# A change to a kernel

A Trainium2 kernel in raw Bass. Each change is traced through the code before it is run; then its result is given, and at the end why.

## The inputs

From the reference program:

~~~python
D_MODEL = 1024
BATCH = 1
SEQ = 256
DEPTH = 1
CHUNK = 64
N_LEFT_CHUNKS = 8
BAND = (N_LEFT_CHUNKS + 1) * CHUNK
D_MIX = D_MODEL
D_ATTN = D_MIX // 2
HEAD_DIM = 64
N_HEADS = D_ATTN // HEAD_DIM
D_POOL = D_MIX - D_ATTN
POOL_WINDOWS = (2, 4, 8, 16)
N_POOL_GROUPS = len(POOL_WINDOWS)
POOL_GROUP_DIM = D_POOL // N_POOL_GROUPS
REL_CLIP = 128
N_REL = 2 * REL_CLIP + 1
D_FF = 2816
D_IN = 3 * D_ATTN + D_POOL
EPS = 1e-6
NEG_INF = -1e30
DEPTH_2 = 2
N_MIXERS = 4
BLOCK_Q = 128
LN_EPS = 1e-5
RMS_EPS = 1e-6
DN_ALPHA = (2 * DEPTH_2) ** 0.25
DN_BETA = (8 * DEPTH_2) ** -0.25
ROPE_THETA = 500000.0
ROPE_FRACTION = 4
FOX_HEADS = 8
FOX_HEAD_DIM = D_MODEL // FOX_HEADS
DSA_HEADS = 8
DSA_HEAD_DIM = D_MODEL // DSA_HEADS
DSA_ROPE_DIM = DSA_HEAD_DIM // ROPE_FRACTION
DSA_NOPE_DIM = DSA_HEAD_DIM - DSA_ROPE_DIM
DSA_KV_RANK = 128
IDX_HEADS = 8
IDX_DIM = 64
IDX_ROPE_DIM = IDX_DIM // ROPE_FRACTION
TOPK_MAX = 256
RWKV_HEAD_DIM = 64
RWKV_HEADS = D_MODEL // RWKV_HEAD_DIM
def setup_inputs(seed=0):
    out = dict(first_inputs(seed))
    for name, value in second_inputs(seed + 1).items():
        if name != "x":
            out[name + "_2"] = value
    return out
def setup_inputs(seed=0):
    import zlib
    import numpy as np
    out = dict(_drawn_inputs(seed))
    spreads = {}
    factors = {'q_norm': 5.716, 'k_norm': 6.284, 'dsa_kv_norm_g_2': 8.0}
    for name, (base, spread) in spreads.items():
        noise = np.random.default_rng([zlib.crc32(name.encode()), seed]).standard_normal(out[name].shape)
        drawn = base * np.exp(spread * noise) if base else spread * noise
        out[name] = jnp.asarray(drawn.astype(out[name].dtype))
    for name, factor in factors.items():
        out[name] = (out[name] * factor).astype(out[name].dtype)
    return out
~~~

## The kernel

This version passes the check below. Parts that the changes do not touch are left out, as marked.

~~~python
from contextlib import ExitStack
import concourse.bass as bass
from concourse import mybir
F32 = mybir.dt.float32
F32R = mybir.dt.float32r
ALU = mybir.AluOpType
ACT = mybir.ActivationFunctionType
AX_X = mybir.AxisListType.X
P = 128
S = 256
NT = S // P
D = 1024
KD = D // P
# ... lines 14 to 20 left out
HALF = KD // 2
NG = FF // P
SLOT = 2048
# ... lines 24 to 29 left out
C_WIN = C_DN[0] + ND
C_WOUT = C_WIN + 8
C_GU[1] = C_WOUT + 4
C_DN[1] = C_GU[1] + NG
C_FG = C_DN[1] + ND
C_FQK = C_FG + 4
C_FV = C_FQK + 8
C_FO = C_FV + 4
C_DM = C_FO + 4
C_DQI = C_DM + 1
C_DQ = C_DQI + 2
C_DG = C_DQ + 4
C_DO = C_DG + 4
N_CHUNKS = C_DO + 4
DOWN, ROW = 4, 7
WF_LO = 32
# ... lines 46 to 52 stand in the diff
HI, DI, IROPE = 8, 64, 16
MISC = RANK + ROPE + DI + HI
MISC_KR, MISC_KI, MISC_WI = RANK, RANK + ROPE, RANK + ROPE + DI
# ... lines 56 to 61 stand in the diff
CS_MASK, CS_MASKM, CS_N = 0, 256, 512
PA_BIAS, PA_BAND, PA_PW, PA_N = 0, 2048, 2048 + 1536, 4096
PB_UK, PB_UV, PB_CA, PB_SA, PB_CI, PB_SI, PB_KVG, PB_LOADED = 0, 768, 1792, 1856, 1920, 1952, 1984, 2112
PB_FOX = 2368
PB_SB, PB_KVT, PB_KIT, PB_KI, PB_KV, PB_KR, PB_WI, PB_KVS = 2368, 2752, 3008, 3264, 3520, 3776, 4032, 4048
def build(nc, a, out):
    ctx = ExitStack()
    with ctx:
        def sb(name, shape, dt=F32):
            return ctx.enter_context(nc.sbuf_tensor(name, shape, dt))
        def sem(name):
            return ctx.enter_context(nc.semaphore(name))
        raw = sb("raw", [P, RING, SLOT])
        whi = sb("whi", [P, RING, SLOT], F32R)
        wlo = sb("wlo", [P, RING, SLOT], F32R)
        X = sb("X", [P, NT, D])
        XN = sb("XN", [P, NT, D])
        xt = sb("xt", [P, KD, 2, S], F32R)
        xth, xtl = xt[:, :, 0, :], xt[:, :, 1, :]
# ... lines 81 to 92 left out
        ps = ctx.enter_context(nc.psum_tensor("ps", [P, 8, BANK], F32))
# ... lines 94 to 111 left out
        def view(mem, at, n, shape=None, /, **kw):
            v = mem[:, at:at + n]
# ... lines 114 to 117 left out
        x_turned = view(work, 7700 - KD * S, KD * S, "p (k s) -> p k s", k=KD)
# ... lines 119 to 124 left out
        q1t = view(work, 0, 1024, "p (k s) -> p k s", k=4)
        k1t = view(work, 1024, 1024, "p (k s) -> p k s", k=4)
# ... lines 127 to 130 left out
        bias1 = view(par, PA_BIAS, 2048, "p (h k) -> p h k", h=H1)
# ... lines 132 to 153 left out
        qit = view(work, 1024, 1024, "p (k s) -> p k s", k=4)
# ... lines 155 to 164 left out
        kit = view(par, PB_KIT, 256)
# ... lines 166 to 184 left out
        raw_landed = [sem(f"raw_landed{i}") for i in range(RING)]
        x_landed, gain0_landed, gains_landed, eye_landed = [sem(f"x_landed{t}") for t in range(NT)], sem("gain0_landed"), sem("gains_landed"), sem("eye_landed")
        zeros_ready = sem("zeros_ready")
        sm_landed, xt_landed = sem("sm_landed"), [sem(f"xt_landed{i}") for i in range(len(PIECES))]
        part_landed, part_hi, part_lo = [sem(f"part_landed{i}") for i in range(N_PARTS + 1)], sem("part_hi"), sem("part_lo")
# ... lines 190 to 203 left out
        s_psum, neg_ready, exp_done, pt_psum, pt_ready, pv_psum = (
            [sem(f"{n}_{i}") for i in range(3)] for n in ("s_psum", "neg_ready", "exp_done", "pt_psum", "pt_ready", "pv_psum"))
# ... lines 206 to 224 left out
        idx_psum, relu_ready, isc_done, topk_order = sem("idx_psum"), sem("relu_ready"), sem("isc_done"), sem("topk_order")
# ... lines 226 to 228 left out
        SCALE1 = DH1 ** -0.5
        SCALE2 = DH2 ** -0.5
        SCALE3 = (ROPE + NOPE) ** -0.5
        WI_SCALE = DI ** -0.5 * HI ** -0.5
        block = ctx.enter_context(nc.Block())
        @block.sync
        def _(sp):
            def chunk(c, src):
                if c >= RING:
                    sp.wait_ge(lo_ready, c - RING + 1)
                n = src.shape[-1]
                sp.dma_start(raw[:, c % RING, 0:n], src).then_inc(raw_landed[c % RING], 16)
            def gate_up(f, blocks):
                with sp.Fori(*blocks) as j:
                    for i in range(4):
# ... lines 244 to 256 stand in the diff
            chunk(3, a["gu0"][3])
            for t in range(NT):
                sp.dma_start(X[:, t, :], a["x"][:, t, :]).then_inc(x_landed[t], 16)
            sp.dma_start(eye[:, :], a["eye"]).then_inc(eye_landed, 16)
            gate_up(0, (1, 3))
            sp.dma_start(cst[:, :], a["cst"]).then_inc(cst_landed, 16)
            sp.dma_start(par[:, :], a["par1"]).then_inc(par_landed, 16)
            sp.dma_start(wf[:, :], a["wf"]).then_inc(wf_landed, 16)
            gate_up(0, (3, 5))
            for i in range(20, NG):
                chunk(C_GU[0] + i, a["gu0"][i])
            for i in range(ND):
                chunk(C_DN[0] + i, a["dn0"][i])
            for i in range(8):
                chunk(C_WIN + i, a["win"][i])
# ... lines 272 to 275 left out
            sp.dma_start(gains[:, 0, :], a["gains"][0]).then_inc(gain0_landed, 16)
# ... lines 277 to 281 left out
            sp.wait_ge(resid_done, 8)
            sp.dma_start(par[:, 0:PB_LOADED], a["par2"]).then_inc(par2_landed, 16)
# ... lines 284 to 292 left out
            sp.wait_ge(neg_ready[1], 2 * H2)
            for i in range(1, 4):
                sp.dma_start(gains[:, i, :], a["gains"][i]).then_inc(gains_landed, 16)
            sp.wait_ge(x2_ready, 2)
            sp.dma_start(gains[:, 0, :], a["gains"][4]).then_inc(gain4_landed, 16)
# ... lines 298 to 305 left out
            for n in (1, 0, 2, 3):
                t, half = n // 2, slice(n % 2 * BANK, (n % 2 + 1) * BANK)
                if n:
                    sp.wait_ge(y_by_dve, n)
                else:
                    sp.wait_ge(y_by_pool, 1)
                sp.dma_start(out[t * P:(t + 1) * P, half], X[:, t, half]).then_inc(y_stored, 16)
            sp.wait_ge(y_stored, 16 * 2 * NT)
        @block.tensor
        def _(pe):
# ... lines 316 to 319 left out
            def both_halves(bank, wh, wl, k, first, last):
                x = xt[:, k, :, :].rearrange("p a s -> p (a s)")
# ... lines 322 to 327 left out
            def tile_sums(bank, wh, wl, u, ks, middle=None):
                w = [slice(k * S + u * P, k * S + (u + 1) * P) for k in ks]
                def high(i):
                    x = xt[:, ks[i], :, :].rearrange("p a s -> p (a s)")
                    return pe.matmul(ps[:, bank, :], wh[:, w[i]], x, start=ks[i] == 0, stop=ks[i] == KD - 1)
                high(0)
                for i, k in enumerate(ks):
# ... lines 335 to 340 left out
            def pair_sums(banks, wh, wl):
                def high(u, k):
                    x = xt[:, k, :, :].rearrange("p a s -> p (a s)")
# ... lines 344 to 369 left out
            def by_tokens(c, k0, kn, cols, banks, first, last, ready=None, end=None):
                wh, wl = take(c)
                def product(k, t):
                    return three(ps[:, banks[t], 0:cols],
                                 xth[:, k0 + k, t * P:(t + 1) * P], xtl[:, k0 + k, t * P:(t + 1) * P],
                                 wh[:, k * cols:(k + 1) * cols], wl[:, k * cols:(k + 1) * cols],
# ... lines 376 to 418 left out
            def ffn(f, n):
                def gate_and_up(j, i):
# ... lines 421 to 438 left out
                    elif in_halves:
                        pe.wait_ge(part_lo, N_PARTS + 1)
# ... lines 441 to 445 left out
                    elif not static or j or f:
# ... lines 447 to 456 left out
                def first_pair():
                    for step, (c, i) in enumerate(STEPS):
                        k0, kn = PIECES[i]
                        whole = step < N_PARTS
                        def high(k, u):
                            x = xt[:, k, :, :].rearrange("p a s -> p (a s)")
                            return pe.matmul(ps[:, 2 * c + u, :], whi[:, c, k * S + u * P:k * S + (u + 1) * P], x, start=k == 0, stop=k == KD - 1)
                        input_ready(n, k0 + kn - 1)
                        if whole:
                            pe.wait_ge(part_hi, step + 1)
# ... lines 467 to 471 left out
                        if whole:
                            pe.wait_ge(part_lo, step + 1)
# ... lines 474 to 507 left out
                    if g < ND - 1:
                        for t in range(NT):
                            for nb in range(2):
                                m = down(g, t, nb)
                        m.then_inc(chunk_used, 1)
                r = 4 * (2 * f)
                down(ND - 1, 0, 0).then_inc(acc_part, 1)
                down(ND - 1, 1, 0).then_inc(acc_part, 1)
                down(ND - 1, 0, 1).then_inc(acc_part, 1)
                pe.wait_ge(resid_done, r + 2)
                turn_half(n + 1, 0)
                down(ND - 1, 1, 1).then_inc(chunk_used, 1)
            def turn_probs(i, h, bank):
                src = [probs1, probs2, probs3][i]
                pe.wait_ge(exp_done[i], 2 * h + 2)
                for b in range(3):
# ... lines 524 to 530 stand in the diff
                for half in range(2):
                    by_tokens(C_WIN + 2 * nb + half, half * HALF, HALF, BANK, [2 * nb, 2 * nb + 1], half == 0, half == 1,
                              ready=(lambda k: first_product(1, k)) if nb == 0 else None)
            for n, bank in enumerate((0, 6)):
                pe.wait_ge(qkn_ready, 2 * n + 2)
                for k in range(4):
                    for t in range(NT):
                        col = (k % 2) * S + t * P
                        m = pe.transpose(ps[:, bank + k // 2, col:col + P], qkn[:, n, t, k * P:(k + 1) * P], ident)
                    if k % 2:
                        m.then_inc(qk1_psum, 1)
            def u_step(k):
                wh, wl = take(C_WIN + 6 + k // HALF)
                for t in range(NT):
                    w = slice((k % HALF) * BANK, (k % HALF + 1) * BANK)
                    m = three(ps[:, 2 + t, :], xth[:, k, t * P:(t + 1) * P], xtl[:, k, t * P:(t + 1) * P], wh[:, w], wl[:, w], k == 0, k == KD - 1)
                if k % HALF == HALF - 1:
                    m.then_inc(chunk_used, 1)
            def scores1(pair):
                if pair == 0:
# ... lines 551 to 562 stand in the diff
                pt = [pt1, pt2, pt3][i]
                pe.wait_ge(pt_ready[i], h + 1)
                o = [ps[:, bank, c:c + n] for c in col]
                pe.matmul(o[0], pt[:, h % 2, 0:P], v[:, 0, h * n:(h + 1) * n], start=True, stop=True)
                pe.matmul(o[1], pt[:, h % 2, P:2 * P], v[:, 0, h * n:(h + 1) * n], start=True, stop=False)
                pe.matmul(o[1], pt[:, h % 2, 2 * P:3 * P], v[:, 1, h * n:(h + 1) * n], start=False, stop=True).then_inc(pv_psum[i], 1)
            def values1(pair):
                pe.wait_ge(pt_ready[0], 2 * pair + 2)
                if pair >= 2:
                    pe.wait_ge(a_done[0], pair - 1)
                heads = [(slice(DH1 * i, DH1 * (i + 1)), i, slice(DH1 * (2 * pair + i), DH1 * (2 * pair + i + 1))) for i in range(2)]
                for rows, i, d in heads:
                    pe.matmul(ps[rows, pair % 2, 0:S], v1[:, 0, d], pt1[:, i, 0:S], start=True, stop=False)
                for rows, i, d in heads:
                    m = pe.matmul(ps[rows, pair % 2, P:S], v1[:, 1, d], pt1[:, i, S:S + P], start=False, stop=True)
                m.then_inc(pv_psum[0], 1)
            def turn_rinv(pair):
                pe.wait_ge(rinv_spread, pair + 1)
                if pair >= 2:
                    pe.wait_ge(a_done[0], pair - 1)
                for t in range(NT):
                    m = pe.transpose(ps[:, pair % 2, S + t * P:S + (t + 1) * P], rinv_wide[:, pair % 2, t, :, :].rearrange("p h d -> p (h d)"), ident)
# ... lines 585 to 600 stand in the diff
                        o = ps[:, 2 + g // 2, (g % 2) * S:(g % 2) * S + S]
                        pe.matmul(o, u_sb[:, 0, g * P:(g + 1) * P], band[:, g, 0:S], start=True, stop=False)
# ... lines 603 to 609 stand in the diff
            def attention_out(nb, p):
                wh, wl = take(C_WOUT + nb)
                for k in (2 * p, 2 * p + 1):
                    w = slice(k * BANK, (k + 1) * BANK)
                    for t in range(NT):
                        m = three(ps[:, 4 + 2 * nb + t, :], a1h[:, k, t * P:(t + 1) * P], a1l[:, k, t * P:(t + 1) * P], wh[:, w], wl[:, w], k == 0, False)
                if p:
                    m.then_inc(chunk_used, 1)
            def turn_next():
                pe.wait_ge(resid_done, 6)
                turn_half(2, 0)
# ... lines 621 to 628 stand in the diff
                if g % 2:
                    m.then_inc(y_psum, 1)
            attention_out(1, 0)
            pe.wait_ge(at_lo, 2)
            attention_out(0, 1)
            attention_out(1, 1)
            pe.wait_ge(p_lo, 4)
            by_tokens(C_WOUT + 2, HALF, HALF, BANK, [4, 5], False, True, end=lambda: None)
            by_tokens(C_WOUT + 3, HALF, HALF, BANK, [6, 7], False, True, end=turn_next)
            ffn(1, 2)
            for nb in range(2):
                for half in range(2):
                    by_tokens(C_FG + 2 * nb + half, half * HALF, HALF, BANK, [2 * nb, 2 * nb + 1], half == 0, half == 1,
                              ready=(lambda k: first_product(3, k)) if nb == 0 else None)
                    if nb and not half:
                        rstd_to_row(2, 7)
                if nb == 0:
                    pe.wait_ge(small_lo, 2)
                    for i, x in enumerate((xth, xtl)):
# ... lines 648 to 659 left out
            def scores2(h):
                if h == 0:
                    pe.wait_ge(qk2_ready, 3 * H2)
                if h >= 2:
                    pe.wait_ge(neg_ready[1], 2 * (h - 1))
                for t in range(NT):
                    m = pe.matmul(ps[:, h % 2, COL[t]:COL[t] + KEYS[t]], q2t[:, h, t * P:(t + 1) * P], k2t[:, h, 0:KEYS[t]], start=True, stop=True)
# ... lines 667 to 689 left out
            for h in range(H2):
                if 2 <= h + 1 < H2:
                    scores2(h + 1)
                if h == H2 - 1:
                    turn_gated(1, gate2, 1)
                    values2(h - 1)
                    pe.wait_ge(neg_ready[1], 2 * H2)
# ... lines 697 to 715 left out
            def one_tile(c, k0, kn, cols, bank, t, first, last, middle=None):
                wh, wl = take(c)
                for k in range(kn):
                    if middle and k == kn // 2:
                        middle()
                    if c == C_DM and k % HALF == 0:
                        pe.wait_ge(y_lo, 2 * t + k // HALF + 1)
                    m = three(ps[:, bank, 0:cols], xth[:, k0 + k, t * P:(t + 1) * P], xtl[:, k0 + k, t * P:(t + 1) * P],
                              wh[:, k * cols:(k + 1) * cols], wl[:, k * cols:(k + 1) * cols], first and k == 0, last and k == kn - 1)
                if t == NT - 1:
                    m.then_inc(chunk_used, 1)
            for t in range(NT):
                one_tile(C_DM, 0, KD, MISC, t, t, True, True)
                one_tile(C_DQI, 0, HALF, BANK, 2 + t, t, True, False)
                if t == 0:
                    turn_y(1, 0)
# ... lines 732 to 745 stand in the diff
            pe.wait_ge(kv_ready, 2)
            pe.wait_ge(kr_ready, 2)
            for j, src in enumerate((ki2, kv)):
                for t in range(NT):
                    m = pe.transpose(ps[:, 0, j * S + t * P:j * S + (t + 1) * P], src[:, t, :], ident)
            m.then_inc(ktr_psum, 1)
            for t in range(NT):
                m = pe.transpose(ps[:, 1, t * P:(t + 1) * P], kr4[:, t, :], ident)
            m.then_inc(ktr_psum, 1)
            pe.wait_ge(qi_ready, 2)
            for k in range(4):
                for t in range(NT):
                    col = (k % 2) * S + t * P
                    m = pe.transpose(ps[:, 2 + k // 2, col:col + P], qi_sb[:, t, k * P:(k + 1) * P], ident)
                if k % 2:
                    m.then_inc(qit_psum, 1)
            queries(1)
# ... lines 763 to 774 stand in the diff
                pe.wait_ge(q_turned, 2 * nb + 2)
                for h in range(4 * nb, 4 * nb + 4):
                    for t in range(NT):
                        col = (h % 2) * S + t * P
                        m = pe.transpose(ps[:, (2 if nb == 0 else 4) + h // 2, col:col + P], q3n[:, t, h * P:(h + 1) * P], ident)
                    if h % 2:
                        m.then_inc(qt_psum, 1)
            pe.wait_ge(relu_ready, 2 * HI)
            turn_queries(0)
            by_tokens(C_DG, 0, HALF, BANK, [4, 5], True, False)
            turn_queries(1)
            by_tokens(C_DG + 1, HALF, HALF, BANK, [4, 5], False, True)
            for h in range(H3):
                if h == 4:
                    pe.wait_ge(q3_ready, 2)
# ... lines 790 to 806 left out
            def scores3(h):
# ... lines 808 to 811 left out
                if h >= 2:
                    pe.wait_ge(neg_ready[2], 2 * (h - 1))
                for t in range(NT):
                    m = pe.matmul(ps[:, h % 2, COL[t]:COL[t] + KEYS[t]], q3t[:, h, t * P:(t + 1) * P], k3t[:, h, 0:KEYS[t]], start=True, stop=True)
# ... lines 816 to 861 left out
            pe.wait_ge(neg_ready[2], 2 * H3)
# ... lines 863 to 868 left out
        def _(act):
            def hi(c):
# ... lines 871 to 873 left out
                act.wait_ge(raw_landed[c % RING], 16 * (c // RING + 1))
                if c >= RING:
                    act.wait_ge(chunk_used, c - RING + 1)
                act.activation(whi[:, c % RING, 0:n], raw[:, c % RING, 0:n], ACT.Copy).then_inc(hi_ready, 1)
# ... lines 878 to 890 left out
            def input_hi(n, k0, kn=HALF):
                for k in range(k0, k0 + kn):
                    if n == 0:
                        src = x_turned[:, k, :]
# ... lines 895 to 902 left out
            def ffn(f):
# ... lines 904 to 936 left out
                with act.Fori(1, 5) as j:
                    for i in range(4):
                        c = C_GU[f] + RING + i
                        cross(j, i)
                        act.wait_ge(raw_landed[c % RING], 16 * (c // RING + 1) + 16 * j)
                        act.wait_ge(chunk_used, c - RING + 1 + 4 * j)
                        act.activation(whi[:, c % RING, :], raw[:, c % RING, :], ACT.Copy).then_inc(hi_ready, 1)
# ... lines 944 to 958 left out
            def exps(i, h):
                buf = [probs1, probs2, probs3][i]
                for t in range(NT):
                    act.wait_ge(neg_ready[i], 2 * h + t + 1)
                    p = buf[:, h % 2, COL[t]:COL[t] + KEYS[t]]
                    act.activation(p, p, ACT.Exp, bias=nmax[:, h, t:t + 1], scale=-1.0, accum_out=sums[:, h, t:t + 1]).then_inc(exp_done[i], 1)
            def attn_hi(n, banks, k0, h=xth):
                for j, b in enumerate(banks):
                    act.wait_ge(at_psum, n + j - 1)
                    act.activation(h[:, k0 + 2 * j:k0 + 2 * j + 2, :], ps[:, b, :].rearrange("p (k s) -> p k s", k=2), ACT.Copy).then_inc(at_hi, 1)
            def spread_rinv(pair):
                act.wait_ge(rinv_ready[0], pair + 1)
                if pair >= 2:
                    act.wait_ge(rinv_turned, pair - 1)
                act.activation(rinv_wide[:, pair % 2, :, :, :], rinv[:, 2 * pair:2 * pair + 2, :].rearrange("p h t -> p t h").unsqueeze(3).broadcast_to([P, NT, 2, DH1]),
                               ACT.Copy).then_inc(rinv_spread, 1)
            def row_of_rinv(pair):
                act.wait_ge(rinv_turned, pair + 1)
                if pair >= 2:
                    act.wait_ge(a_done[0], pair - 1)
                act.activation(rinv_rows[:, pair % 2, :], ps[:, pair % 2, S:2 * S], ACT.Copy).then_inc(rinv_row, 1)
            def outputs_hi(half):
                act.wait_ge(a_done[0], 2 * half + 2)
                act.activation(a1h[:, 2 * half:2 * half + 2, :], attn1[:, 2 * half:2 * half + 2, :], ACT.Copy).then_inc(at_hi, 1)
            def part_high(c, cols, part):
# ... lines 984 to 991 stand in the diff
            for step, (c, i) in enumerate(STEPS):
                k, n = PIECES[i]
                if c == 0:
                    act.wait_ge(xt_landed[i], 16)
                    input_hi(0, k, n)
                part_high(c, slice(k * S, (k + n) * S), step if step < N_PARTS else None)
            part_high(2, slice(0, D), N_PARTS)
            part_high(2, slice(D, 2 * D), None)
            hi(3)
            ffn(0)
            enter(1, C_DN[0] + ND - 1 + RING)
            norm(1)
            act.wait_ge(rstd_ready, 2)
            for nb in range(3):
                hi(C_WIN + 2 * nb + RING)
# ... lines 1007 to 1015 left out
                if nb < 2:
                    hi(C_WIN + 2 * nb + 1 + RING)
            act.wait_ge(chunk_used, C_WIN + 6)
            for t in range(NT):
                act.activation(v1[:, t, :], ps[:, 4 + t, :], ACT.Copy, scale=rstd[:, t:t + 1]).then_inc(v1_ready, 1)
            for b in range(2):
                act.wait_ge(qk1_psum, 3 + b)
                act.activation(k1t[:, 2 * b:2 * b + 2, :].rearrange("p k s -> p (k s)"), ps[:, 6 + b, :], ACT.Copy,
                               scale=sm[:, SM_GK:SM_GK + 1]).then_inc(k1_ready, 1)
            hi(C_WIN + 5 + RING)
            for h in range(H1):
                exps(0, h)
                if h == 3:
                    hi(C_WIN + 6 + RING)
                if h == 6:
                    act.wait_ge(chunk_used, C_WIN + 8)
# ... lines 1032 to 1044 stand in the diff
                act.wait_ge(y_psum, g // 2 + 1)
                act.activation(xth[:, 4 + g, :], ps[:, 2 + g // 2, (g % 2) * S:(g % 2) * S + S], ACT.Copy,
                               scale=sm[:, SM_PS + g:SM_PS + g + 1]).then_inc(p_hi, 1)
            hi(C_WIN + 7 + RING)
            hi(C_WOUT + RING)
            hi(C_WOUT + 1 + RING)
            hi(C_WOUT + 2 + RING)
            enter(2, C_WOUT + 3 + RING)
            norm(2)
            act.wait_ge(wf_landed, 16)
            act.activation(wf_parts[:, :, 0:H2], wf[:, :].rearrange("p (k h) -> p k h", k=KD), ACT.Copy).then_inc(small_hi, 1)
            ffn(1)
            enter(3, C_DN[1] + ND - 1 + RING)
            norm(3)
            act.wait_ge(rstd_ready, 4)
            for nb in range(2):
# ... lines 1061 to 1128 left out
            for t in range(NT):
                act.activation(qi_sb[:, t, :].rearrange("p (h d) -> p h d", h=HI)[:, :, IROPE:DI],
                               ps[:, 2 + t, :].rearrange("p (h d) -> p h d", h=HI)[:, :, IROPE:DI], ACT.Copy).then_inc(qi_rest, 1)
            def relu(h):
                act.wait_ge(idx_psum, h + 1)
                if h >= 2:
                    act.wait_ge(isc_done, 2 * (h - 1))
                for t in range(NT):
                    act.activation(relu_sb[:, h % 2, COL[t]:COL[t] + KEYS[t]], ps[:, h % 4, COL[t]:COL[t] + KEYS[t]], ACT.Relu).then_inc(relu_ready, 1)
# ... lines 1138 to 1146 left out
            act.activation(kit, ps[:, 0, 0:S], ACT.Copy)
# ... lines 1148 to 1151 left out
            for b in range(2):
                act.wait_ge(qit_psum, b + 1)
                act.activation(qit[:, 2 * b:2 * b + 2, :].rearrange("p k s -> p (k s)"), ps[:, 2 + b, :], ACT.Copy).then_inc(qit_ready, 1)
# ... lines 1155 to 1189 left out
                exps(2, h)
                if h == H3 - 2:
                    attn_hi(6, [4], 0)
                    hi(C_DG + 2 + RING)
            attn_hi(7, [5], 2)
            load_table(ACT.Silu)
            act.wait_ge(gate_raw, 1)
            act.activation(gate3[:, 0, BANK:D], gate3[:, 0, BANK:D], ACT.Silu).then_inc(gate_ready, 1)
            act.wait_ge(chunk_used, C_DG + 4)
            act.activation(gate3[:, 1, BANK:D], ps[:, 3, :], ACT.Silu).then_inc(gate_ready, 1)
            hi(C_DG + 3 + RING)
            attn_hi(8, [6, 7], 4)
            load_table(ACT.Sqrt)
            ln_std(1, 0)
            act.wait_ge(last_stats, 2)
            act.activation(X[:, 0, 0:BANK], X[:, 0, 0:BANK], ACT.Identity, bias=neg_mean, scale=rstd[:, 0:1]).then_inc(last_normed, 1)
# ... lines 1206 to 1215 stand in the diff
                pool.wait_ge(lo_ready, c)
                pool.wait_ge(hi_ready, c + 1)
                pool.tensor_tensor(wlo[:, c % RING, 0:n], raw[:, c % RING, 0:n], whi[:, c % RING, 0:n].bitcast(F32), ALU.subtract).then_inc(lo_ready, 1)
            for c in [C_WOUT + 1, C_WOUT + 2] + list(range(C_FO, C_DQ)):
                lo(c)
            pool.wait_ge(krt_ready, 1)
            pool.tensor_copy(k3t[NOPE:P, :, :], krt[NOPE:P, :].unsqueeze(1).broadcast_to([ROPE, H3, S])).then_inc(kr_spread, 1)
            def rotate_queries(nb):
                q = q3n[:, :, nb * BANK:(nb + 1) * BANK].rearrange("p t (h d) -> p t h d", h=H3 // 2)
                half = ROPE // 2
                pool.wait_ge(q_out, 2 * nb + 2)
                if nb:
                    pool.wait_ge(q_turned, 2 * nb)
                for t in range(NT):
                    wide = lambda x: x.unsqueeze(1).broadcast_to([P, H3 // 2, x.shape[-1]])
# ... lines 1231 to 1249 left out
        def _(dve):
            def lo(c):
# ... lines 1252 to 1255 left out
                dve.tensor_tensor(wlo[:, c % RING, 0:n], raw[:, c % RING, 0:n], whi[:, c % RING, 0:n].bitcast(F32), ALU.subtract).then_inc(lo_ready, 1)
# ... lines 1257 to 1259 left out
            def input_lo(n, k0, kn=HALF):
                for k in range(k0, k0 + kn):
                    dve.wait_ge(xt_hi, KD * n + k + 1)
                    src = x_turned[:, k, :] if n == 0 else ps[:, k, 0:S]
# ... lines 1264 to 1282 left out
            def ffn(f, parts):
# ... lines 1284 to 1291 left out
                def hidden(at, n, b):
                    dve.wait_ge(silu_done, NG * f + n)
                    dve.wait_ge(gate_scaled, NG * f + n)
                    dve.tensor_tensor(h_sb[:, at, :], gu_sb[:, b, 0, :], gu_sb[:, b, 1, :], ALU.mult).then_inc(h_done, 1)
# ... lines 1296 to 1316 left out
                with dve.Fori(1, 5) as j:
                    for i in range(4):
# ... lines 1319 to 1323 left out
                        dve.tensor_tensor(wlo[:, c % RING, :], raw[:, c % RING, :], whi[:, c % RING, :].bitcast(F32), ALU.subtract).then_inc(lo_ready, 1)
# ... lines 1325 to 1339 left out
                for n, (t, nb) in enumerate(((0, 0), (1, 0), (0, 1), (1, 1))):
# ... lines 1341 to 1347 left out
            def masked(i, h, add, bank=0):
                buf = [probs1, probs2, probs3][i]
                dve.wait_ge(s_psum[i], h + 1)
                if h >= 2:
                    dve.wait_ge(pt_psum[i], h - 1)
                for t in range(NT):
                    dve.tensor_tensor_reduce(out=buf[:, h % 2, COL[t]:COL[t] + KEYS[t]], in0=ps[:, bank + h % 2, COL[t]:COL[t] + KEYS[t]], in1=add(t),
                                             scale=-1.0, scalar=-LOWEST, op0=ALU.add, op1=ALU.min, accum_out=nmax[:, h, t:t + 1]).then_inc(neg_ready[i], 1)
# ... lines 1356 to 1361 left out
            def attn_lo(n, banks, k0, hi=xth, rest=xtl):
                for j, b in enumerate(banks):
# ... lines 1364 to 1366 left out
            def part_rest(c, cols, part):
# ... lines 1368 to 1371 left out
                dve.tensor_tensor(wlo[:, c, cols], raw[:, c, cols], whi[:, c, cols].bitcast(F32), ALU.subtract).then_inc(lo_ready if part is None else part_lo, 1)
# ... lines 1373 to 1375 left out
            for step, (c, i) in enumerate(STEPS):
                k, n = PIECES[i]
                if c == 0:
                    dve.wait_ge(xt_landed[i], 16)
                    input_lo(0, k, n)
                part_rest(c, slice(k * S, (k + n) * S), step if step < N_PARTS else None)
            part_rest(2, slice(0, D), N_PARTS)
# ... lines 1383 to 1390 left out
            for nb in range(2):
                lo(C_WIN + 2 * nb + RING)
                for t in range(NT):
                    dve.wait_ge(qk_sq, 2 * nb + t + 1)
                    dve.reduce_sum(qkss[:, nb, t, :], sq[:, nb, t, :].rearrange("p (h d) -> p h d", h=H1), AX_X).then_inc(qk_ss, 1)
                if nb == 0:
                    lo(C_WIN + 1 + RING)
            for n in range(2):
# ... lines 1399 to 1401 left out
                dve.tensor_tensor(qkss[:, n, :, :], qkss[:, n, :, :], rstd.unsqueeze(2).broadcast_to([P, NT, H1]), ALU.mult).then_inc(qk_inv, 1)
                dve.wait_ge(qk_inv, 2 * n + 2)
                for t in range(NT):
                    dve.tensor_tensor(qkn[:, n, t, :].rearrange("p (h d) -> p h d", h=H1), ps[:, 2 * n + t, :].rearrange("p (h d) -> p h d", h=H1),
                                      qkss[:, n, t, :].unsqueeze(2).broadcast_to([P, H1, DH1]), ALU.mult).then_inc(qkn_ready, 1)
            lo(C_WIN + 3 + RING)
            lo(C_WIN + 4 + RING)
            for b in range(2):
                dve.wait_ge(qk1_psum, b + 1)
                dve.tensor_scalar(q1t[:, 2 * b:2 * b + 2, :].rearrange("p k s -> p (k s)"), ps[:, b, :], sm[:, SM_GQ:SM_GQ + 1], SCALE1, ALU.mult, ALU.mult).then_inc(q1_ready, 1)
            dve.wait_ge(par_landed, 16)
            def rinv_of(pair):
                dve.wait_ge(exp_done[0], 4 * pair + 4)
                heads = slice(2 * pair, 2 * pair + 2)
                dve.reciprocal(rinv[:, heads, :], sums[:, heads, :]).then_inc(rinv_ready[0], 1)
            def divided(pair):
                dve.wait_ge(pv_psum[0], pair + 1)
                dve.wait_ge(rinv_row, pair + 1)
                dve.tensor_tensor(attn1[:, pair, :], ps[:, pair % 2, 0:S], rinv_rows[:, pair % 2, :], ALU.mult).then_inc(a_done[0], 1)
            def outputs_lo(half):
                dve.wait_ge(at_hi, half + 1)
# ... lines 1423 to 1429 stand in the diff
                if h >= 1:
                    probs_out(0, h - 1, 6 + (h - 1) % 2)
                if h % 2 == 0 and h >= 2:
                    rinv_of(h // 2 - 1)
                if h in (4, 6):
                    divided(h // 2 - 2)
            outputs_lo(0)
            rinv_of(3)
            dve.wait_ge(d_psum, 1)
            dve.tensor_copy(d_t[:, 0:2, :].rearrange("p g s -> p (g s)"), ps[:, 2, :]).then_inc(d_dve, 1)
            probs_out(0, H1 - 1, 6 + (H1 - 1) % 2)
            divided(2)
            divided(3)
            outputs_lo(1)
            for g in range(4):
# ... lines 1445 to 1503 left out
            def causal(h):
                masked(1, h, lambda t: bias2[:, h, 0:P] if t == 0 else bias2[:, h, P:3 * P])
# ... lines 1506 to 1538 left out
            def y_parts_lo(t, half):
                dve.wait_ge(y_hi, 2 * t + half + 1)
                at = (slice(None), slice(half * HALF, (half + 1) * HALF), slice(t * P, (t + 1) * P))
                dve.tensor_tensor(xtl[at], ps[:, 4 + 2 * t + half, :].rearrange("p (k s) -> p k s", k=HALF), xth[at].bitcast(F32), ALU.subtract).then_inc(y_lo, 1)
            def layer_norm(r, c_out, parts, g_slot, b_slot, done):
                n_res = 4 * (3 + r)
                step = 8 * r
# ... lines 1546 to 1550 left out
                for t in range(NT):
# ... lines 1552 to 1565 left out
                    step += 1
                    dve.wait_ge(ln_order, step)
# ... lines 1568 to 1584 left out
                    step += 2
                    dve.wait_ge(ln_order, step)
                    finish(0)
                    centre(1)
                    step += 1
                    dve.wait_ge(ln_order, step)
# ... lines 1591 to 1619 left out
            for t in range(NT):
# ... lines 1621 to 1627 left out
                dve.tensor_copy(ki[:, 0, IROPE:DI], m[:, MISC_KI + IROPE:MISC_WI])
# ... lines 1629 to 1642 left out
            def index(h):
                for t in range(NT):
                    dve.wait_ge(relu_ready, 2 * h + t + 1)
                    if h:
                        dve.wait_ge(isc_done, 2 * (h - 1) + t + 1)
                    s = isc[:, COL[t]:COL[t] + KEYS[t]]
                    base = s if h else (mask[:, P:2 * P] if t == 0 else mask)
                    dve.scalar_tensor_tensor(out=s, in0=relu_sb[:, h % 2, COL[t]:COL[t] + KEYS[t]], scalar=wi[:, t, h:h + 1], in1=base,
                                             op0=ALU.mult, op1=ALU.add).then_inc(isc_done, 1)
            n_topk = [0]
            def both(op):
                for t in range(NT):
                    if n_topk[0] >= NT:
                        dve.wait_ge(topk_order, n_topk[0] - NT + 1)
                    op(t, slice(COL[t], COL[t] + KEYS[t])).then_inc(topk_order, 1)
# ... lines 1658 to 1673 left out
            for h in range(HI):
                index(h)
# ... lines 1676 to 1688 left out
            for h in range(H3):
                if h in (3, 5):
                    lo(C_DO + h // 2 - 1)
                masked(2, h, lambda t: sel_bias[:, COL[t]:COL[t] + KEYS[t]])
# ... lines 1693 to 1725 left out
            for nb, c in enumerate((left, right)):
# ... lines 1727 to 1739 left out
            for nb, c in enumerate((left, right)):
# ... lines 1741 to 1756 left out
def constants():
# ... lines 1758 to 1767 left out
    for g, w in enumerate((2, 4, 8, 16)):
# ... lines 1769 to 1780 left out
def arrays_of(i):
# ... lines 1782 to 1785 left out
    def blocks(w, kn, cols):
        rows, n = w.shape
        return w.reshape(rows // (kn * P), kn, P, n // cols, cols).transpose(3, 0, 2, 1, 4).reshape(-1, P, kn * cols)
# ... lines 1789 to 1797 left out
    a["xt"] = i["x"][0].T.reshape(KD, P, S).transpose(1, 0, 2)
# ... lines 1799 to 1809 left out
    for n, name in enumerate(("ffn1_norm", "mix_norm", "ffn2_norm", "final_norm")):
# ... lines 1811 to 1824 left out
    q, ckv, kr, qi, ki, wi, g = np.split(i["dsa_w_in_2"], np.cumsum([D, RANK, ROPE, HI * DI, DI, HI]).tolist(), axis=1)
# ... lines 1826 to 1845 left out
~~~

## The check

Each version is built for the chip and then run in the instruction-level simulator with its race detector on. The run must end, and the outputs must be finite and agree with the reference within bounds. A version can fail by a data race, a semaphore race, a deadlock, NaN or inf, wrong values, a read of memory that it has not written, or a refusal by the build. The simulator fills memory that was never written with NaN and refuses most reads of bytes that still belong to an earlier tile.

## Change 1, to the kernel above

~~~diff
--- before.py
+++ after.py
@@ -46,7 +46,7 @@
 WF_ROWS = WF_LO + 8
 PIECES = [(0, 1), (1, 1), (2, 2), (4, 2), (6, 2)]
 N_PARTS = 2 * (len(PIECES) - 1)
-STEPS = [(0, 0), (0, 1), (1, 0), (1, 1)] + [(c, i) for i in range(2, len(PIECES)) for c in range(2)]
+STEPS = [(c, i) for i in range(len(PIECES)) for c in range(2)]
 H1, DH1 = 8, 64
 H2, DH2 = 8, 128
 H3, ROPE, NOPE, RANK = 8, 32, 96, 128
@@ -56,6 +56,7 @@
 TOPK = min(256, S // 4)
 KEYS = [P, 2 * P]
 COL = [0, P]
+SCORES1 = [4, 0, 4, 4]
 SPAN = KEYS[0] + KEYS[1]
 SM_GQ, SM_GK, SM_PS, SM_BF, SM_EPS_RMS, SM_EPS_LN, SM_GAIN, SM_N = 0, 1, 2, 6, 14, 15, 16, 48
 EY_ID, EY_ONES, EY_N = 0, 128, 256
@@ -244,13 +245,20 @@
                         slot = (C_GU[f] + i) % RING
                         sp.wait_ge(lo_ready, C_GU[f] + i - RING + 1 + 4 * j)
                         sp.dma_start(raw[:, slot, :], a[f"gu{f}"][bass.ds(4 * j + i, 1)].rearrange("o p n -> p (o n)")).then_inc(raw_landed[slot], 16)
-            for step, (c, i) in enumerate(STEPS):
+            def x_piece(i):
+                k, n = PIECES[i]
+                sp.dma_start(x_turned[:, k:k + n, :], a["xt"][:, k:k + n, :]).then_inc(xt_landed[i], 16)
+            def weight_piece(step):
+                c, i = STEPS[step]
                 k, n = PIECES[i]
                 cols = slice(k * S, (k + n) * S)
-                if step < 2:
-                    sp.dma_start(x_turned[:, k:k + n, :], a["xt"][:, k:k + n, :]).then_inc(xt_landed[i], 16)
-                else:
-                    sp.dma_start(raw[:, c, cols], a["gu0"][c][:, cols]).then_inc(part_landed[step] if step < N_PARTS else raw_landed[c], 16)
+                sp.dma_start(raw[:, c, cols], a["gu0"][c][:, cols]).then_inc(part_landed[step] if step < N_PARTS else raw_landed[c], 16)
+            x_piece(0)
+            weight_piece(1)
+            weight_piece(2)
+            x_piece(2)
+            for step in range(4, len(STEPS)):
+                weight_piece(step)
             for i in range(2):
                 cols = slice(i * D, (i + 1) * D)
                 sp.dma_start(raw[:, 2, cols], a["gu0"][2][:, cols]).then_inc(part_landed[N_PARTS] if i < 1 else raw_landed[2], 16)
@@ -524,7 +532,7 @@
                     m = pe.transpose(ps[:, bank, b * P:(b + 1) * P], src[:, h % 2, b * P:(b + 1) * P], ident)
                 m.then_inc(pt_psum[i], 1)
             pe.wait_ge(zeros_ready, 1)
-            for _ in range(9):
+            for _ in range(11):
                 pe.matmul(ps[:, DOWN + 3, 0:P], idle, idle, start=True, stop=True)
             ffn(0, 0)
             for nb in range(3):
@@ -551,12 +559,12 @@
                     pe.wait_ge(q1_ready, 2)
                     pe.wait_ge(k1_ready, 2)
                     pe.wait_ge(v1_ready, 2)
-                else:
-                    pe.wait_ge(neg_ready[0], 4 * pair)
+                elif pair > 1:
+                    pe.wait_ge(neg_ready[0], 4 if pair == 2 else 12)
                 for t in range(NT):
                     for i in range(2):
                         at = slice(DH1 * i, DH1 * (i + 1))
-                        m = pe.matmul(ps[:, 4 + i, COL[t]:COL[t] + KEYS[t]], q1t[at, pair, t * P:(t + 1) * P], k1t[at, pair, 0:KEYS[t]], start=True, stop=True)
+                        m = pe.matmul(ps[:, SCORES1[pair] + i, COL[t]:COL[t] + KEYS[t]], q1t[at, pair, t * P:(t + 1) * P], k1t[at, pair, 0:KEYS[t]], start=True, stop=True)
                         if t == NT - 1:
                             m.then_inc(s_psum[0], 1)
             def values(i, h, v, bank, col, n):
@@ -585,16 +593,15 @@
                 m.then_inc(rinv_turned, 1)
             u_step(0)
             scores1(0)
+            scores1(1)
             for h in range(H1):
                 if h + 1 < H1:
-                    if h % 2:
+                    if h % 2 and h >= 3:
                         scores1((h + 1) // 2)
-                        if h >= 3:
-                            values1((h - 3) // 2)
-                            turn_rinv((h - 3) // 2)
+                        values1((h - 3) // 2)
+                        turn_rinv((h - 3) // 2)
                     u_step(h + 1)
                 else:
-                    values1(2)
                     pe.wait_ge(par_landed, 16)
                     pe.wait_ge(u_ready, 2)
                     for g in range(4):
@@ -603,7 +610,6 @@
                         m = pe.matmul(o[:, P:S], u_sb[:, 1, g * P:(g + 1) * P], band[:, g, S:S + P], start=False, stop=True)
                         if g % 2:
                             m.then_inc(d_psum, 1)
-                    turn_rinv(2)
                 if h >= 2:
                     pe.wait_ge(pt_ready[0], h - 1)
                 turn_probs(0, h, 6 + h % 2)
@@ -621,8 +627,10 @@
             pe.wait_ge(at_lo, 1)
             pe.wait_ge(neg_ready[0], 2 * H1)
             attention_out(0, 0)
-            values1(H1 // 2 - 1)
-            turn_rinv(H1 // 2 - 1)
+            for pair in (2, 3):
+                values1(pair)
+            for pair in (2, 3):
+                turn_rinv(pair)
             for g in range(4):
                 pe.wait_ge(d_act if g // 2 else d_dve, 1)
                 m = pe.matmul(ps[:, 2 + g // 2, (g % 2) * S:(g % 2) * S + S], pool_w[:, g, :], d_t[:, g, :], start=True, stop=True)
@@ -732,14 +740,17 @@
                 one_tile(C_DQI + 1, HALF, HALF, BANK, 2 + t, t, False, True, middle=(lambda: turn_y(1, 1)) if t == 0 else None)
             def queries(i, ready=None):
                 by_tokens(C_DQ + i, (i % 2) * HALF, HALF, BANK, [4 + i // 2 * 2, 5 + i // 2 * 2], i % 2 == 0, i % 2 == 1, ready=ready)
-            def index(h):
-                if h >= 4:
-                    pe.wait_ge(relu_ready, 2 * (h - 3))
-                at = DI * (h % 2)
-                for t in range(NT):
-                    m = pe.matmul(ps[:, h % 4, COL[t]:COL[t] + KEYS[t]], qit[at:at + DI, h // 2, t * P:(t + 1) * P],
-                                  kit[at:at + DI, 0:KEYS[t]], start=True, stop=True)
-                m.then_inc(idx_psum, 1)
+            def index(pair):
+                if pair >= 2:
+                    pe.wait_ge(relu_ready, 4 * (pair - 1))
+                for t in range(NT):
+                    for i in range(2):
+                        h = 2 * pair + i
+                        at = DI * i
+                        m = pe.matmul(ps[:, h % 4, COL[t]:COL[t] + KEYS[t]], qit[at:at + DI, pair, t * P:(t + 1) * P],
+                                      kit[at:at + DI, 0:KEYS[t]], start=True, stop=True)
+                        if t == NT - 1:
+                            m.then_inc(idx_psum, 1)
             queries(0)
             pe.wait_ge(misc_copied, 1)
             pe.wait_ge(ki_ready, 2)
@@ -763,12 +774,12 @@
             pe.wait_ge(kit_ready, 1)
             pe.wait_ge(krt_ready, 1)
             pe.wait_ge(qit_ready, 2)
-            for h in range(4):
-                index(h)
+            for pair in range(2):
+                index(pair)
             def more_index(k):
-                if k % HALF >= 2:
-                    for h in (4 + 2 * (k % 2), 5 + 2 * (k % 2)):
-                        index(h)
+                if k % HALF == HALF - 1:
+                    for pair in (2, 3):
+                        index(pair)
             queries(2, more_index)
             queries(3)
             def turn_queries(nb):
@@ -984,8 +995,9 @@
                 act.wait_ge(raw_landed[c] if part is None else part_landed[part], 16)
                 act.activation(whi[:, c, cols], raw[:, c, cols], ACT.Copy).then_inc(hi_ready if part is None else part_hi, 1)
             act.dma_start(sm[:, :], a["sm"]).then_inc(sm_landed, 16)
-            for step in range(2):
-                act.dma_start(raw[:, 0, step * S:(step + 1) * S], a["gu0"][0][:, step * S:(step + 1) * S]).then_inc(part_landed[step], 16)
+            act.dma_start(raw[:, 0, 0:S], a["gu0"][0][:, 0:S]).then_inc(part_landed[0], 16)
+            act.dma_start(x_turned[:, 1:2, :], a["xt"][:, 1:2, :]).then_inc(xt_landed[1], 16)
+            act.dma_start(raw[:, 1, S:2 * S], a["gu0"][1][:, S:2 * S]).then_inc(part_landed[3], 16)
             act.wait_ge(zeros_ready, 2)
             load_table(ACT.Sqrt)
             act.wait_ge(sm_landed, 16)
@@ -1032,13 +1044,14 @@
                     act.activation(u_sb[:, 0, :], ps[:, 2, :], ACT.Copy, scale=rstd[:, 0:1]).then_inc(u_ready, 1)
                 if h % 2 == 0 and h >= 2:
                     spread_rinv(h // 2 - 1)
-                if h % 2 and h >= 3:
+                if h % 2 and 3 <= h < H1 - 1:
                     row_of_rinv(h // 2 - 1)
                 if h == 6:
                     outputs_hi(0)
             act.wait_ge(d_psum, 2)
             act.activation(d_t[:, 2:4, :].rearrange("p g s -> p (g s)"), ps[:, 3, :], ACT.Copy).then_inc(d_act, 1)
             spread_rinv(3)
+            row_of_rinv(2)
             row_of_rinv(3)
             outputs_hi(1)
             for g in range(4):
@@ -1206,10 +1219,9 @@
             ln_std(1, 1)
         @block.gpsimd
         def _(pool):
-            for i in range(2, len(PIECES)):
+            pool.wait_ge(xt_landed[0], 16)
+            for i in range(3, len(PIECES)):
                 k, n = PIECES[i]
-                if i == 3:
-                    pool.wait_ge(xt_landed[0], 16)
                 pool.dma_start(x_turned[:, k:k + n, :], a["xt"][:, k:k + n, :]).then_inc(xt_landed[i], 16)
             def lo(c):
                 n = size[c]
@@ -1423,7 +1435,7 @@
                 k = slice(2 * half, 2 * half + 2)
                 dve.tensor_tensor(a1l[:, k, :], attn1[:, k, :], a1h[:, k, :].bitcast(F32), ALU.subtract).then_inc(at_lo, 1)
             for h in range(H1):
-                masked(0, h, lambda t: bias1[:, h, P:2 * P] if t == 0 else bias1[:, h, :], 4)
+                masked(0, h, lambda t: bias1[:, h, P:2 * P] if t == 0 else bias1[:, h, :], SCORES1[h // 2])
                 if h == H1 - 1:
                     dve.wait_ge(chunk_used, C_WIN + 8)
                     dve.tensor_scalar(u_sb[:, 1, :], ps[:, 3, :], rstd[:, 1:2], None, ALU.mult).then_inc(u_ready, 1)
~~~

### Trace

1. Hunks in order.
- `STEPS` becomes plain (i, c) order, ten steps.
- `SCORES1 = [4, 0, 4, 4]` is new: a PSUM base bank per head pair.
- Sync issues x pieces 0 and 2 and weight steps 1, 2, 4 to 9.
- The tensor engine's idle matmuls go from 9 to 11, bank `DOWN + 3`.
- `scores1` changes its waits on `neg_ready[0]` and its bank.
- The loop over `H1` issues `scores1(1)` up front and loses `values1(2)` and `turn_rinv(2)`.
- These two reappear after `attention_out(0, 0)`, with pair 3.
- `index` goes by pairs, banks `h % 4`, `relu_ready`; `more_index` follows.
- Scalar engine: opening DMAs; `row_of_rinv(2)` moves behind the loop.
- GpSimd loads only x pieces 3 and 4.
- DVE `masked` takes `SCORES1[h // 2]`.

2. Is every opening piece loaded once? The steps are 0 (0,0), 1 (1,0), 2 (0,1), 3 (1,1), 4 (0,2), 5 (1,2), 6 (0,3), 7 (1,3), 8 (0,4), 9 (1,4). Sync has 1, 2, 4 to 9. The scalar queue has `raw[:, 0, 0:S]` on `part_landed[0]` and `raw[:, 1, S:2 * S]` on `part_landed[3]`, which are steps 0 and 3. X pieces: 0 and 2 on sync, 1 on scalar, 3 and 4 on GpSimd, each with its own `xt_landed[i]`. Steps 8 and 9 use `raw_landed[0]` and `raw_landed[1]`, 16 each. Nothing is missing or doubled.

3. Do the consumers follow the new order? The ACT and DVE loops and `first_pair` all enumerate `STEPS`, so `part_hi` and `part_lo` count the same steps. Input pieces are split at c == 0, for i = 0, 1, 2, 3, 4, so `xt_hi` still rises in k order. Each bank `2 * c + u` gets k = 0 first with `start=k == 0`. This hunk holds, and the two extra idle matmuls write the same bank as the nine.

4. Is `scores1(1)` in banks 0 and 1 safe at its issue? `scores1(0)` has waited `q1_ready` 2, `k1_ready` 2 and `v1_ready` 2. The transposes in banks 0 and 1 were last read by the DVE's `ps[:, b, :]` into `q1t`, which posts `q1_ready`. So those banks are free. The two heads sit on row halves 0:64 and 64:128 and write different banks, which satisfies the row-tile rule of the Trainium skill's PSUM page.

5. Do the new `neg_ready` values match? Heads 0 and 1 give 4, heads 2 and 3 give 8, heads 4 and 5 give 12. Pair 2 reuses banks 4 and 5 after 4; pair 3 reuses them after 12. Both are exact. `s_psum` reaches 4 early; `masked(h)` waits h + 1, still in head order.

6. Can `values1(0)` overwrite bank 0 while head 2 is still read there? It waits `pt_ready[0]` 2. The DVE issues `masked(0, 2, ...)` before `probs_out(0, 1, ...)`, whose completion is that second count, and the PSUM page calls the VectorE queue strict FIFO. For pair 1, bank 1, `masked(3)` precedes `probs_out(0, 3)`. The order rests on the DVE's own sequence, which suffices.

7. What waited on the moved `values1(2)`? It alone makes `pv_psum[0]` equal 3, by `m.then_inc(pv_psum[0], 1)`, and it reads `pt1[:, i, ...]` for i = 0, 1. So pt1 is used through two slots: heads 4 and 6 share slot 0, heads 5 and 7 slot 1. Head 6's copy into slot 0 must come after `values1(2)`.

8. Where is head 6's copy? In the DVE loop at h = 7: `masked(0, 7, ...)`, the `u_sb` write, then `probs_out(0, 6, 6)`. Only after the loop does the DVE reach `outputs_lo(0)`, whose instruction does `.then_inc(at_lo, 1)`.

9. Where is `values1(2)` now? After `pe.wait_ge(at_lo, 1)`, `pe.wait_ge(neg_ready[0], 2 * H1)` and `attention_out(0, 0)`. So `values1(2)` needs `at_lo` 1, which the DVE posts after `probs_out(0, 6)`. The slot reuse therefore asks for `values1(2)` before `probs_out(0, 6)`, while the program asks for the reverse.

10. Does `probs_out` hold a wait for the reuse? Its body is left out. Test on the kernel before the change, which passes: what else printed could order head 6's copy after `values1(2)`? The pre-change tensor queue ran `turn_probs(0, 6, 6)` at h = 6 and `values1(2)` at h = 7. The DVE's waits ahead of that copy reach no further: `masked(7)` needs `s_psum` 8 and `pt_psum` 6, the `u_sb` write needs `chunk_used` `C_WIN + 8` from `u_step(7)` at h = 6, and `divided(1)` at h = 6 needs `pv_psum` 2. A wait on head 6's transposes needs only `pt_psum` 7. None follows `values1(2)`. A passing race check therefore implies a wait that covers `values1(2)`, likely a `pv_psum[0]` wait of 3, in the unseen body for head 6.

11. Run it. PE: h = 3 does `scores1(2)`, `values1(0)`, `turn_rinv(0)`; h = 5 does `scores1(3)`, `values1(1)`, `turn_rinv(1)`, leaving `pv_psum[0]` = 2. At h = 7 it does the band matmuls, waits `pt_ready[0]` 6 (`probs_out(0, 5)`, met), issues `turn_probs(0, 7, 7)`, then stops at `at_lo` 1. DVE: at h = 7 `masked` is done, `neg_ready[0]` is 16, and `probs_out(0, 6)` waits for `pv_psum[0]` 3. `at_lo` stays 0. Each waits for the other on every schedule. Were that wait absent, the copy would overwrite head 4's probabilities before the matmul reads them.

12. Does the scalar engine open the cycle? `outputs_hi(0)` at h = 6 needs `a_done[0]` 2, from `divided(1)`, so `at_hi` 1 is posted. That frees `outputs_lo(0)`'s own wait, but the DVE does not get there. The cycle stands.

13. The index pairs: `relu_ready` counts 2 per head. Pair 2 (heads 4, 5, banks 0, 1) waits 4, heads 0 and 1 done; pair 3 waits 8. `more_index` at k = 3 issues both pairs once. The two heads of a pair use different row halves and different banks. No fault here.

14. Later rinv order: `spread_rinv(2)` at h = 6, then `spread_rinv(3)`, `row_of_rinv(2)`, `row_of_rinv(3)`; PE turns 2 then 3, each gated by `a_done[0]` 1 and 2. It is consistent, but it lies behind the stall.

15. Weighing: the opening DMAs, score banks and index pairs hold. The moved `values1(2)` closes a loop: PE waits `at_lo`, DVE waits `pv_psum[0]`. The one unseen line is likely, given the passing version. The forecast is a deadlock, met in the first mixer; wrong values from `pt1` slot 0 are the distant alternative.

Verdict before the run: it deadlocks (chance of passing: 4 in 100).

### Result

The version deadlocked.

~~~text
DeadlockException: Deadlock detected!
simulate(): machine quiescent with 9 timeline(s) still parked — deadlock:
  Core 0: DVE waits for PE, PE waits for DVE.
  The program has branches, so an instruction said to be still to come may never run.
  Core 0: DVE is stuck at I-4958 (TensorCopy, kernel.py:1373): pv_psum_0 (Sem184) is 2 and must be >= 3. PE I-1429 (Matmult, kernel.py:585) would add 1, but comes 17 instructions after I-1411, where PE is stuck; 1 more instruction would add to it.
  Core 0: PE is stuck at I-1411 (EventSemaphore, just before kernel.py:325): at_lo (Sem198) is 0 and must be >= 1. DVE I-4960 (TensorTensor, kernel.py:1436) would add 1, but comes 1 instruction after I-4958, where DVE is stuck; 9 more instructions would add to it.
  Core 0: PL is stuck at I-4538 (EventSemaphore, just before kernel.py:1230): lo_ready (Sem133) is 44 and must be >= 94. DVE I-4986 (TensorTensor, kernel.py:1268) would add 1, but comes 16 instructions after I-4958, where DVE is stuck; 56 more instructions would add to it.
  Core 0: ACT is stuck at I-3948 (EventSemaphore, just before kernel.py:984): rinv_ready_0 (Sem187) is 3 and must be >= 4. DVE I-4962 (Reciprocal, kernel.py:1428) would add 1, but comes 2 instructions after I-4958, where DVE is stuck.
  Core 0: SP is stuck at I-218 (DMACopy, kernel.py:241): lo_ready (Sem133) is 44 and must be >= 45. PL
~~~

## Trying a fix

Steps 9 to 11 found it: the DVE's TensorCopy, likely `probs_out(0, 6)`, needs pv_psum_0 at 3 but has 2, while PE needs at_lo at 1. `values1(2)` must precede that wait; pair 3 and both `turn_rinv` calls can stay late.

~~~diff
--- before.py
+++ after.py
@@ -625,9 +625,9 @@
                 pe.wait_ge(resid_done, 6)
                 turn_half(2, 0)
+            values1(2)
             pe.wait_ge(at_lo, 1)
             pe.wait_ge(neg_ready[0], 2 * H1)
             attention_out(0, 0)
-            for pair in (2, 3):
-                values1(pair)
+            values1(3)
             for pair in (2, 3):
                 turn_rinv(pair)
~~~

`values1(2)` needs only `pt_ready[0]` 6 and `a_done[0]` 1, both posted before the DVE's copy of head 6. It raises `pv_psum[0]` to 3, so the DVE reaches `at_lo` 1. Pair 3 still raises the count to 4. The late reciprocal order traces clean: spreads 3 and 4, turns 3 and 4, rows 3 and 4. The remaining risk is a fault behind the stall, such as in the paired index products. Chance of passing: 90 in 100.

The patched version passed the check.

The run confirms that the third `pv_psum[0]` count ahead of the `at_lo` wait ends the stall; the patched version was not run on a chip. The patch cures the fault. It gives up only the pairing of `values1(2)` with `values1(3)`, now split by `attention_out(0, 0)`. The `else` branch at h = 7 is another place for the call. The index, score-bank and late reciprocal hunks passed together. Naming `probs_out(0, 6)` rested on a left-out body.

## Why change 1 failed

The deciding rule, from the message and the program order, is that an increment behind a wait cannot help satisfy that wait. Before the change, `values1(2)` stood in the `else` branch at h = 7, ahead of the `at_lo` wait on the tensor queue, so the slots of `pt1` were freed in time. A chip would likely hang too (not run): the Trainium skill's hang page lists unsatisfiable semaphore waits as a cause.

The trace in hindsight. The forecast was right. Step 11 decided it, with steps 7 to 10, and these hold.

Step 10 rested on the left-out body of `probs_out`; it inferred a wait for 3 from the race-free earlier kernel, and the message shows a DVE copy waiting for that count. That also settles the alternative of the overwrite in `pt1` slot 0: the wait exists, and the change does not touch it. Step 12 agrees with the message: ACT is past `outputs_hi(0)` and is stuck later, at `rinv_ready_0`. Steps 13 and 14 concern work behind the stall, which the failing run could not judge. The patched version keeps the first-piece, score-bank, index and late reciprocal changes, and it passed with them together.

To carry over. When an instruction whose increment another engine waits for is moved later on its queue, such as a matmul that frees a shared buffer slot, list the waits it now stands behind, and check that none of them depends, directly or through other engines, on an instruction that first waits for that increment.
